# A change to a kernel

A Trainium2 kernel in raw Bass. Each change is traced through the code before it is run; then its result is given, and at the end why.

## The inputs

From the reference program:

~~~python
D_MODEL = 1024
BATCH = 1
SEQ = 1024
DEPTH = 2
DEC_BATCH = 1
DEC_SEQ = 32
PAST_LEN = 512
CHUNK = 64
ROPE_THETA = 10000.0
EPS = 1e-6
NEG_BIG = -1e30
LB_FLOOR = 1e-20
H_A = 6
DA = 32
DV_A = 64
H_B = 5
D_B = 64
H_I = 4
D_I = 64
TOPK_MAX = 256
H_C = 5
DK_C = 64
DV_C = 64
MIX = H_A * DV_A + H_B * D_B + H_C * DV_C
D_FF = 2816
CONV_W = 3
QB_A = 128
QB_B = CHUNK
IN_SIZES = (H_A * 2 * DA, H_A * 2 * DA, H_A * DV_A,
            H_B * D_B, H_B * D_B, H_B * D_B,
            H_I * D_I, D_I, H_I,
            H_C * DK_C, H_C * DK_C, H_C * DV_C, H_C * DV_C)
W_IN = int(sum(IN_SIZES))
IN_OFFSETS = tuple(int(o) for o in np.cumsum(IN_SIZES)[:-1])
kernel_name = "hymba_style_diff_dsa_hgrn2_streaming_step"
F32 = jnp.float32
_drawn_inputs = setup_inputs
def setup_inputs(seed: int = 0) -> dict:
    key = jax.random.key(seed)
    ks = jax.random.split(key, 25)
    def nrm(k, shape, scale):
        return scale * jax.random.normal(k, shape, F32)
    return {
        "x_prompt": nrm(ks[0], (BATCH, SEQ, D_MODEL), 1.0),
        "x_sample": nrm(ks[1], (DEC_BATCH, DEC_SEQ, D_MODEL), 1.0),
        "cache_a_k": nrm(ks[2], (DEPTH, DEC_BATCH, PAST_LEN, H_A, 2 * DA), 1.0),
        "cache_a_v": nrm(ks[3], (DEPTH, DEC_BATCH, PAST_LEN, H_A, DV_A), 1.0),
        "cache_b_k": nrm(ks[4], (DEPTH, DEC_BATCH, PAST_LEN, H_B, D_B), 1.0),
        "cache_b_v": nrm(ks[5], (DEPTH, DEC_BATCH, PAST_LEN, H_B, D_B), 1.0),
        "cache_b_kidx": nrm(ks[6], (DEPTH, DEC_BATCH, PAST_LEN, D_I), 1.0),
        "state_c": nrm(ks[7], (DEPTH, DEC_BATCH, H_C, DK_C, DV_C), 0.3),
        "state_ffn_conv": nrm(ks[8], (DEPTH, DEC_BATCH, CONV_W - 1, D_FF), 1.0),
        "norm1": 1.0 + nrm(ks[9], (DEPTH, D_MODEL), 0.02),
        "w_in": nrm(ks[10], (DEPTH, D_MODEL, W_IN), D_MODEL ** -0.5),
        "lam_q1": nrm(ks[11], (DEPTH, DA), 0.1),
        "lam_k1": nrm(ks[12], (DEPTH, DA), 0.1),
        "lam_q2": nrm(ks[13], (DEPTH, DA), 0.1),
        "lam_k2": nrm(ks[14], (DEPTH, DA), 0.1),
        "a_norm": 1.0 + nrm(ks[15], (DEPTH, DV_A), 0.02),
        "c_lower": nrm(ks[16], (DEPTH, H_C * DK_C), 0.1),
        "c_norm": 1.0 + nrm(ks[17], (DEPTH, DV_C), 0.02),
        "w_out": nrm(ks[18], (DEPTH, MIX, D_MODEL), 0.5 * MIX ** -0.5),
        "norm2": 1.0 + nrm(ks[19], (DEPTH, D_MODEL), 0.02),
        "ffn_up": nrm(ks[20], (DEPTH, D_MODEL, 2 * D_FF), D_MODEL ** -0.5),
        "ffn_conv_w": nrm(ks[21], (DEPTH, CONV_W, D_FF), CONV_W ** -0.5),
        "ffn_conv_b": nrm(ks[22], (DEPTH, D_FF), 0.01),
        "ffn_down": nrm(ks[23], (DEPTH, D_FF, D_MODEL), 0.5 * D_FF ** -0.5),
        "final_norm": 1.0 + nrm(ks[24], (D_MODEL,), 0.02),
    }
def setup_inputs(seed=0):
    import zlib
    import numpy as np
    out = dict(_drawn_inputs(seed))
    spreads = {}
    factors = {'state_c': 3.891,
     'lam_q2': 3.852,
     'lam_k2': 5.946,
     'a_norm': 7.896,
     'c_norm': 24.656,
     'norm2': 2.79,
     'ffn_conv_b': 8.0,
     'final_norm': 8.109,
     'cache_b_k': 2.905}
    for name, (base, spread) in spreads.items():
        noise = np.random.default_rng([zlib.crc32(name.encode()), seed]).standard_normal(out[name].shape)
        drawn = base * np.exp(spread * noise) if base else spread * noise
        out[name] = jnp.asarray(drawn.astype(out[name].dtype))
    for name, factor in factors.items():
        out[name] = (out[name] * factor).astype(out[name].dtype)
    return out
~~~

## The kernel

This version passes the check below. Parts that the changes do not touch are left out, as marked.

~~~python
import concourse.bass as bass
from concourse import mybir
from collections import namedtuple
from contextlib import ExitStack
F32 = mybir.dt.float32
ALU = mybir.AluOpType
ACT = mybir.ActivationFunctionType
AX = mybir.AxisListType.X
P = 128
L, DM, TP, TS, PAST = 2, 1024, 1024, 32, 512
T = TP + TS
KD = DM // P
HA, HB, HC, HI, D = 6, 5, 5, 4, 64
DFF = 2816
NF = DFF // P
EPS = 1e-6
NEG = -1e30
SENTINEL = -3e38
TOP_P, TOP_S = 256, (PAST + TS) // 4
HALF = TP // 2
C0 = (0, HALF + TS)
W = (HALF + TS, HALF)
GRP = (((0, 272), (272, 272)), ((0, 256), (256, 256)))
GMAX = 272
WMAX = 544
Unit = namedtuple("Unit", "slot col w nk key vt bias prompt")
UNITS = ([], [])
# ... lines 28 to 35 left out
NBIAS = 3328
R_IQ, R_IK, R_BQ, R_BK, R_CQ, R_CF, R_CG, R_IW, R_AQ, R_AK = 0, 256, 320, 640, 960, 1280, 1600, 1984, 2048, 2432
NPT = 22
FT = [(g, p, x) for g, ps in (("b", (0, 1, 3, 2)), ("a", (0, 1, 2))) for p in ps for x in range(2)]
FT += [("c", p, 0) for p in range(8)]
BUNDLES = []
# ... lines 42 to 44 left out
NB = len(BUNDLES)
BUNDLE_OF = [BUNDLES.index((g, p)) for g, p, x in FT]
ROPED = 7
C_AV, C_BV, C_CI, WN = 0, 384, 704, 1024
NCH, CW = 4, 256
SECTIONS = (("b", 8, (1, 2)), ("a", 14, (0,)), ("c", NPT, (3,)))
P_N1, P_N2, P_CONV, P_HIST, P_AG, P_CG, P_LI, PCOLS = 0, 8, 16, 104, 148, 149, 150, 152
LEVELS = (64, 32, 16, 8, 4, 2)
NL = 5
PARTS = ((0, 6), (6, 12), (12, 17), (17, 22))
HSLOTS = 8
NW, WSLOT, NRES, NTO = 3, 2048, 2, 2
SUM = KD - 2
QW, KW, VW = WMAX, 1056, 9 * P
Turn = namedtuple("Turn", "kind l h n p j g0 ng q")
TURNS, TILES, STAGE = [], [], {}
def _turn(kind, l, h, n=0, p=0, j=0, ng=1, load=None):
    g0 = TURNS[-1].g0 + TURNS[-1].ng if TURNS else 0
    if load is not None and load not in TILES[-NW:]:
        TILES.append(load)
    q = len(TILES) - 1 - TILES[::-1].index(load) if load is not None else -1
    TURNS.append(Turn(kind, l, h, n, p, j, g0, ng, q))
def _norm(l, h, which, j, direct=0):
    _turn("nsq", l, h, which, direct, j)
    _turn("nsc", l, h, which, direct, j, ng=0)
# ... lines 70 to 83 left out
def _added(kind, l, h, p, norm):
    for j in range(2):
        for n in range(KD):
            _turn(kind, l, h, n, p, j, load=(kind, l, h, n, p))
            if (n, j) == (2, 1):
                _norm(*norm, 0)
# ... lines 90 to 104 left out
def _finish(h):
    _norm(L, h, 2, 1)
    _turn("y", L, h, ng=0)
def _stage(name, make, *args):
    a = len(TURNS)
    make(*args)
    STAGE[name] = (a, len(TURNS))
# ... lines 112 to 115 left out
NG = TURNS[-1].g0 + TURNS[-1].ng
TILE_DONE = [max(t.g0 + t.ng for t in TURNS if t.q == q) for q in range(len(TILES))]
NORMS = [k for k, t in enumerate(TURNS) if t.kind == "nsq"]
PROJS = [(0, 0), (0, 1), (1, 0), (1, 1)]
LAST = {(t.kind, t.l, t.h, t.n, t.p): k for k, t in enumerate(TURNS)}
T_TURN = {(t.l, t.h, t.p, t.n): i for i, t in enumerate([t for t in TURNS if t.kind == "t"])}
ADDS = {k: i for i, k in enumerate([k for k, t in enumerate(TURNS) if t.kind in ("wo", "dn")])}
T_COUNT = {m: sum(1 for t in TURNS if t.kind == "t" and PROJS.index((t.l, t.h)) <= m) for m in range(4)}
def section_end(m, g):
    l, h = PROJS[m]
    return LAST["t", l, h, UNITS[h][-1].slot, [x for x in SECTIONS if x[0] == g][0][2][-1]] + 1
T_SECTION = {(m, g): sum(1 for t in TURNS[:section_end(m, g)] if t.kind == "t") for m in range(4) for g in "abc"}
B_SECTION = {g: max(r for r, x in enumerate(BUNDLES) if x[0] == g) for g in "abc"}
def groups_done(name):
    t = TURNS[STAGE[name][1] - 1]
    return t.g0 + t.ng
def stored(m, r):
    n = 0
    for i in range(m * NB + r + 1):
        if i % 2 == (m * NB + r) % 2:
            g, p = BUNDLES[i % NB]
            n += 1 if g == "c" else 3 if (g, p) == ("b", 3) else 2
    return 16 * n
Item = namedtuple("Item", "g pair hh unit first last")
HEADS = {"a": HA, "b": HB, "c": HC}
TILE_OF = {"a": (0, 1, 2), "c": (3, 4, 5), "b": (6, 7, 5)}
def _items(h):
    out = []
    for g in "ba":
        for pair in range(3):
            first, nh = len(out), min(2, HEADS[g] - 2 * pair)
            if g == "b":
                out += [Item(g, pair, hh, u, first, hh == nh - 1) for u in UNITS[h] for hh in range(nh)]
            else:
                out += [Item(g, pair, hh, u, first, True) for hh in range(nh) for u in UNITS[h]]
    return out
def half_of(it):
    return 1 if (it.g, it.pair) == ("b", 2) else it.hh
ITEMS = [_items(m % 2) for m in range(4)]
MAPS = {"a": 2, "b": 1}
I0, M0, G0, CB0, IV0 = [], [], [], [], []
# ... lines 157 to 169 left out
def kv_loads(m, j):
    if j >= 6:
        return 4 if m % 2 == 0 else 3
    return 7 if m % 2 == 0 else 5
def kv_loaded(m, j):
    jj = m * 9 + j
    return 16 * sum(kv_loads(i // 9, i % 9) for i in range(jj + 1) if i % 2 == jj % 2)
PICKS = [[u for u in UNITS[h] if u.nk > 2 * P] for h in range(2)]
ROUNDS = [[(TOP_P if u.prompt else TOP_S) // 8 for u in PICKS[h]] for h in range(2)]
BURST = 2
def _pick_steps(h):
    out = [("load", 0, 0), ("dots", 0, 0)]
    for y, r in enumerate(ROUNDS[h]):
        out += [("near", y, 0), ("far", y, 0)]
        n = -(-r // BURST)
        out += [("pick", y, z) for z in range(n)]
    return out
PICK_STEPS = [_pick_steps(h) for h in range(2)]
IX_LOADS = [7 + len(PICKS[0]), 5 + len(PICKS[1])]
CSTEPS = 10
MSTEPS = 4
HEAD_NORMS = ((("a", 0),), (("a", 1), ("c", 0)), (("a", 2), ("c", 1)), (("c", 2),))
NORM_PAIRS = [x for part in HEAD_NORMS for x in part]
NPAIR = len(NORM_PAIRS)
def pair_norm(m, g, pair):
    return NPAIR * m + NORM_PAIRS.index((g, pair))
def pair_norm_before(m, g, pair):
    if pair:
        return pair_norm(m, g, pair - 1) + 1
    return pair_norm(m - 1, g, 2) + 1 if m else 0
def turn_time(t):
    wide = GRP[t.h][t.j][1] / 1000
    if t.kind in ("y", "nsc"):
        return 0
    if t.kind == "nsq":
        return 4 if t.p else 2
    return 3 if t.kind == "t" else 13.3 * wide * (5.5 / 8 if t.kind == "dn" else 1)
# ... lines 207 to 234 left out
LAG = 6
def step_groups(m):
    items = ITEMS[m]
    firsts = sorted({it.first for it in items})
    out = ["b"]
    for s in range(len(items) + 3):
        g = items[min(s, len(items) - 1)].g
        if s - 3 in firsts and s > 3:
            g = max(g, "bac"[(firsts.index(s - 3) + 1) // 3], key="bac".index)
        out.append(g)
    return out
# ... lines 246 to 249 left out
        for i, (pe, act, dve, wait) in enumerate(step_times(kind, m)):
# ... lines 251 to 271 left out
def turns_of(*names):
    return [i for n in names for i in range(*STAGE[n])]
LEAD = 22
_first, _last = turns_of("P00", "P01"), turns_of("P11", "F10", "Y0")
STEPS = [(kind, m) for m in range(4) for kind in "XBCM"]
PLAN = "".join((
# ... lines 278 to 283 left out
class Lane:
    def __init__(self, eng):
        self.eng, self.passed = eng, {}
    def wait_ge(self, sem, n):
        if n > self.passed.get(id(sem), 0):
            self.passed[id(sem)] = n
            self.eng.wait_ge(sem, n)
class Chain:
    def __init__(self, lane, sem):
        self.lane, self.sem, self.n = lane, sem, 0
    def __call__(self, ins):
        self.n += 1
        ins.then_inc(self.sem, 1)
        self.lane.wait_ge(self.sem, self.n)
PROJ_BEFORE = (1, 2, 3, 3)
WO_DONE = [max(t.g0 + t.ng for t in TURNS if t.kind == "wo" and (t.l, t.h) == PROJS[m]) for m in range(4)]
DN_DONE = {(m, p): max(t.g0 + t.ng for t in TURNS if t.kind == "dn" and (t.l, t.h) == PROJS[m] and t.p == p)
           for m in range(4) for p in range(len(PARTS))}
def build(nc, io):
    ctx = ExitStack()
    with ctx:
        def sb(name, shape):
            return ctx.enter_context(nc.sbuf_tensor(name, shape, F32))
        def sem(name):
            return ctx.enter_context(nc.semaphore(name))
        ident, mean, hmean = sb("ident", [P, P]), sb("mean", [P, P]), sb("hmean", [P, P])
        lmask, bmask = sb("lmask", [P, NL, 32]), sb("bmask", [P, 4, 32])
# ... lines 311 to 324 left out
        stout, carry = sb("stout", [P, 2, 3, D]), sb("carry", [P, 3, D])
        bias = sb("bias", [P, NBIAS])
        heads = sb("heads", [P, 4, WMAX])
        kv = sb("kv", [P, 2, QW + KW + VW])
        scr = sb("scr", [P, 5120])
        PS = ctx.enter_context(nc.psum_tensor("PS", [P, 8, 512], F32))
        projT, projN = io["projT"], io["projN"]
# ... lines 332 to 338 left out
        zb = work_d[:, 6536:7082]
        s_const, s_mean = sem("s_const"), sem("s_mean")
        s_x = [[sem(f"s_x{h}{k}") for k in range(KD)] for h in range(2)]
        s_pre_exp, s_pre_sum, s_set = sem("s_pre_exp"), sem("s_pre_sum"), sem("s_set")
        s_w = [sem(f"s_w{i}") for i in range(NW)]
        s_mm, s_ea, s_res = sem("s_mm"), sem("s_ea"), sem("s_res")
        s_sq, s_acc, s_xn = sem("s_sq"), sem("s_acc"), sem("s_xn")
        s_tab, s_roped = sem("s_tab"), sem("s_roped")
        s_st = [sem("s_st0"), sem("s_st1")]
        s_to = [sem(f"s_to{i}") for i in range(NTO)]
        s_conv, s_th, s_h, s_tail, s_y = sem("s_conv"), sem("s_th"), sem("s_h"), sem("s_tail"), sem("s_y")
        d_self, d_own = sem("d_self"), sem("d_own")
        x_in, x_dots, x_relu, x_acc, x_bias = sem("x_in"), sem("x_dots"), sem("x_relu"), sem("x_acc"), sem("x_bias")
        s_kv = [sem("s_kv0"), sem("s_kv1")]
        s_sc, s_ng, s_ex, s_cb, s_iv = sem("s_sc"), sem("s_ng"), sem("s_ex"), sem("s_cb"), sem("s_iv")
        s_tr, s_pc, s_pv, s_o = sem("s_tr"), sem("s_pc"), sem("s_pv"), sem("s_o")
        c_s0, c_eg, c_x, c_ln, c_b = sem("c_s0"), sem("c_eg"), sem("c_x"), sem("c_ln"), sem("c_b")
        c_d, c_e, c_m, c_tk, c_kt = sem("c_d"), sem("c_e"), sem("c_m"), sem("c_tk"), sem("c_kt")
        c_su, c_st, c_pr, c_at, c_bk = sem("c_su"), sem("c_st"), sem("c_pr"), sem("c_at"), sem("c_bk")
        c_o, c_out, c_so = sem("c_o"), sem("c_out"), sem("c_so")
        m_in, m_sq, m_mn, m_ln = sem("m_in"), sem("m_sq"), sem("m_mn"), sem("m_ln")
        m_ri, m_th, s_ct = sem("m_ri"), sem("m_th"), sem("s_ct")
        def q_of(j):
            return kv[:, j % 2, 0:QW]
        def k_of(j):
            return kv[:, j % 2, QW:QW + KW]
        def v_of(j):
            return kv[:, j % 2, QW + KW:].rearrange("p (i c) -> p i c", c=P)
        def wtile(q, i, width=P):
            return wring[:, q % NW, i * width:(i + 1) * width]
        def weights_in(pe, q):
            pe.wait_ge(s_w[q % NW], 16 * (q // NW + 1))
        def dbank(g):
            return 6 + g % 2
        def bank_free(pe, g):
            pe.wait_ge(s_ea, max(0, g - 1))
        def xcols(h, c, cw):
            return slice(C0[h] + c, C0[h] + c + cw)
        def cols_of(t):
            if t.kind == "t":
                return UNITS[t.h][t.n].col, UNITS[t.h][t.n].col + UNITS[t.h][t.n].w
            return GRP[t.h][t.j][0], sum(GRP[t.h][t.j])
        def norms_before(k):
            return sum(1 for i in NORMS if i < k)
        def norm_of(k):
            t = TURNS[k]
            return max(i for i, z in enumerate(NORMS) if z < k and TURNS[z].h == t.h and (t.kind in ("t", "y") or TURNS[z].j == t.j))
        def last_user(k):
            a, b = cols_of(TURNS[k])
            return max([x.g0 + x.ng for x in TURNS[:k] if x.kind in ("f", "t", "a", "g") and cols_of(x)[0] < b and cols_of(x)[1] > a] + [0])
        def bbank(s, u):
            return 2 * (s % 2) if u.nk > 512 else s % 4
        def abank(s, u, x):
            return 2 * x if u.nk > 512 else 2 * (s % 2) + x
# ... lines 393 to 395 left out
        def pair_rows(g, pair):
            return D * min(2, HEADS[g] - 2 * pair)
        def square_of(kk, c, cw):
            return heads[:, kk // 2, GMAX * (kk % 2):GMAX * (kk % 2) + cw]
        def idx_views(h):
            nk = 544 if h == 0 else TP
            w, kw = W[h], KW if h == 0 else TP
            a = 2 * w
            b = a + kw
            c = b + 2 * nk
            return (scr[:, 0:a].rearrange("p (r t) -> p r t", r=2), scr[:, a:b],
                    scr[:, b:c].rearrange("p (r t) -> p r t", r=2), scr[:, c:c + nk])
        def soft(s, m):
            return scr[:, (2 * (s % 2) + m) * 1024:(2 * (s % 2) + m + 1) * 1024]
        pt = scr[:, 4096:5120].rearrange("p (i c) -> p i c", c=P)
        pt2 = scr[:, 3072:4096].rearrange("p (i c) -> p i c", c=P)
        def pt_of(it):
            return pt2 if it.g == "b" and it.hh else pt
        xl = scr[:, 0:3264].rearrange("p (i t) -> p i t", i=6)
        eb = scr[:, 3264:4352].rearrange("p (i t) -> p i t", i=2)
        bcum = scr[:, 4352:4896]
        md = scr[:, 3264:3904].rearrange("p (t c) -> p t c", t=4)
        ad = scr[:, 3904:4032].rearrange("p (t c) -> p t c", t=4)
        mds = scr[:, 4032:4192]
        qe, kd = bias[:, 0:544], bias[:, 544:1088]
        at_ = bias[:, 1088:2112].rearrange("p (h t c) -> p h t c", h=2, t=4)
        kdT = bias[:, 2112:2752].rearrange("p (t c) -> p t c", c=P)
        st = bias[:, 2752:3072].rearrange("p (t c) -> p t c", c=D)
        ats = bias[:, 3072:3136].rearrange("p (h c) -> p h c", h=2)
        cs0 = bias[:, 3136:3328].rearrange("p (g c) -> p g c", g=3)
        def sync_program(sp):
            sp.eng.dma_start(mean[:], io["mean"]).then_inc(s_mean, 16)
            for k in range(KD):
                sp.eng.dma_start(xT[:, k, 0:W[0]], io["xT"][k * P:(k + 1) * P, 0:W[0]]).then_inc(s_x[0][k], 16)
            def load_rest():
                for t, name in ((par, "params"), (fgain, "fgain"), (clow, "clow"), (ident, "ident"), (lmask, "lmask"), (bmask, "bmask"),
                                (hmean, "hmean")):
                    sp.eng.dma_start(t[:], io[name]).then_inc(s_const, 16)
                sp.eng.dma_start(scr[:, 0:256].rearrange("p (l c) -> p l c", l=L), io["lam"]).then_inc(s_const, 16)
                for k in range(KD):
                    sp.eng.dma_start(xT[:, k, C0[1]:T], io["xT"][k * P:(k + 1) * P, C0[1]:T]).then_inc(s_x[1][k], 16)
            def load_tile(q):
                kind, l, h, n, p = TILES[q]
                if q >= NW:
                    sp.wait_ge(s_mm, TILE_DONE[q - NW])
                if kind == "dn":
                    a, b = PARTS[p]
                    src = io["wd"][l, n, :, a * P:b * P]
                else:
                    src = {"f": lambda: io["wf"][l, n], "t": lambda: io["wn"][l, p], "wo": lambda: io["wo"][l, n],
                           "u": lambda: io["wu"][l, n]}[kind]()
                sp.eng.dma_start(wring[:, q % NW, 0:src.shape[1]], src).then_inc(s_w[q % NW], 16)
            def store_bundle(m, l, h, r):
                g, p = BUNDLES[r]
                s = (m * NB + r) % 2
                cols = slice(C0[h], C0[h] + W[h])
                if g == "c":
                    sp.wait_ge(s_ea, TURNS[LAST["f", l, h, 2 * ROPED + p, 0]].g0 + 1)
# ... lines 454 to 464 left out
            def store_rows(l, h, p, slot):
                i = T_TURN[l, h, p, slot]
                u = UNITS[h][slot]
                k = next(k for k, t in enumerate(TURNS) if (t.kind, t.l, t.h, t.p, t.n) == ("t", l, h, p, slot))
                sp.wait_ge(s_ea, TURNS[k].g0 + 1)
                r0 = C0[h] + u.col
                sp.eng.dma_start(projN[l, r0:r0 + u.w, p * CW:(p + 1) * CW], tout[:u.w, i % NTO, :]).then_inc(s_to[i % NTO], 16)
# ... lines 472 to 504 left out
            for i in range(NTO):
                sp.wait_ge(s_to[i], 16 * len([x for x in T_TURN.values() if x % NTO == i]))
            sp.wait_ge(c_so, 16 * HC * 4)
        def dense_tensor(pe):
            for k, t in enumerate(TURNS):
# ... lines 510 to 556 left out
            def dots(y, pr):
                u = PICKS[h][y]
                n = ndots + 4 * y + 2 * pr
                pe.wait_ge(x_relu, n)
                for a in range(0, u.nk, 512):
                    b = min(u.nk, a + 512)
                    for hh in range(2):
                        r = slice(D * hh, D * hh + D)
                        mm = nc.tensor.matmul(PS[:u.w, 2 * hh + a // 512, 0:b - a], iq[r, pr, u.col:u.col + u.w],
                                              ik[r, u.key + a:u.key + b], start=True, stop=True)
                        if b == u.nk:
                            mm.then_inc(x_dots, 1)
# ... lines 569 to 580 left out
        def att_tensor(pe, m):
# ... lines 582 to 615 left out
            def turned(s, z):
# ... lines 617 to 621 left out
                else:
                    pe.wait_ge(s_iv, IV0[m][s] + 1)
                pe.wait_ge(s_pc, G0[m][s] + z)
                for kt in range(4 * z, min(4 * z + 4, -(-u.nk // P))):
# ... lines 626 to 665 left out
        def head_means(pe, m, part):
            for g, p in HEAD_NORMS[part]:
                n = pair_norm(m, g, p)
                pw = pair_rows(g, p)
                pe.wait_ge(m_sq, n + 1)
                for z, (c, cw) in enumerate(GRP[m % 2]):
                    mm = nc.tensor.matmul(PS[:pw, mean_bank[g] + z, 0:cw], hmean[:pw, :pw], root_of[g][:pw, c:c + cw], start=True, stop=True)
                mm.then_inc(m_mn, 1)
        def hgrn_tensor(pe, m):
            h = m % 2
            for g in range(3):
                N, j, nh = 3 * m + g, 9 * m + 6 + g, 2 if g < 2 else 1
                zq, kk_, v = q_of(j), k_of(j), v_of(j)
                def pair(dst, lhs, rhs, sc, tc, w):
                    return nc.tensor.matmul(dst, lhs[:, sc:sc + w], rhs[:, tc:tc + w], start=True, stop=True)
# ... lines 681 to 695 left out
                for step in range(CSTEPS):
# ... lines 697 to 719 left out
                    elif step in (5, 6, 7):
# ... lines 721 to 725 left out
                        if step == 7:
                            if h == 0:
                                pe.wait_ge(c_st, N + 1)
                                for z in range(2, 7):
                                    for hh in range(nh):
                                        r = slice(D * hh, D * hh + D)
                                        lhs, rhs = (xl[r, z], xl[r, z]) if z < 6 else (kk_[r], zq[r])
                                        mm = pair(PS[0:32, 4 + hh, 32 * (z - 2):32 * (z - 1)], lhs, rhs, HALF, HALF, TS)
                            mm.then_inc(c_pr, 1)
                    elif step == 8:
                        pe.wait_ge(c_at, N + 1)
                        pe.wait_ge(c_bk, N + 1)
                        pe.wait_ge(c_st, N + 1)
# ... lines 739 to 753 left out
        def merge_tensor(pe, m):
            for step in range(MSTEPS):
                if step == 1:
                    head_means(pe, m, 3)
                yield
        def dense_scalar(act):
            pending = None
            for k, t in enumerate(TURNS):
# ... lines 762 to 772 left out
                elif t.kind == "nsc":
                    z = TURNS[k - 1]
                    act.wait_ge(s_xn, KD * (norms_before(k) - 1))
                    act.wait_ge(s_mm, z.g0 + 1)
                    nc.scalar.activation(inv[:, c:c + cw], PS[:, dbank(z.g0), 0:cw], ACT.Sqrt, bias=epst[:]).then_inc(s_ea, 1)
                elif t.kind in ("wo", "dn"):
                    i = ADDS[k]
# ... lines 780 to 782 left out
                elif t.kind == "f":
                    m = PROJS.index((t.l, t.h))
                    g, p, x = FT[t.n]
                    R = m * NB + BUNDLE_OF[t.n]
# ... lines 787 to 796 left out
                elif t.kind in ("a", "g"):
                    m = PROJS.index((t.l, t.h))
                    U = m * NF + t.n
# ... lines 800 to 851 left out
        def idx_scalar(act, m):
# ... lines 853 to 855 left out
            def relu(y, pr):
                u = PICKS[h][y]
                for hh in range(2):
                    n = ndots + 4 * y + 2 * pr + hh
                    act.wait_ge(x_dots, n + 1)
                    act.wait_ge(x_acc, max(0, n - 1))
                    src = PS[:u.w, 2 * hh:2 * hh + 2, :].rearrange("p b w -> p (b w)")[:, 0:u.nk]
                    nc.scalar.activation(rl[:u.w, hh, 0:u.nk], src, ACT.Relu, scale=D ** -0.5 * HI ** -0.5).then_inc(x_relu, 1)
            for what, y, z in PICK_STEPS[h]:
                if what == "load":
# ... lines 866 to 889 left out
        def att_scalar(act, m):
# ... lines 891 to 908 left out
            def copies(s, z):
                g, pair, hh, u, first, last = items[s]
                if 512 * z >= u.nk:
                    return
                act.wait_ge(s_pv, I0[m] + s - (hh if g == "b" else 0))
                act.wait_ge(s_tr, G0[m][s] + z + 1)
                n = min(4 * z + 4, -(-u.nk // P)) - 4 * z
                kw = min(P, u.nk - 512 * z)
                src = PS[:kw, 4, 0:n * P].rearrange("p (t w) -> p t w", w=P)
                nc.scalar.activation(pt_of(items[s])[:kw, 4 * z:4 * z + n, 0:u.w], src[:, :, 0:u.w], ACT.Copy).then_inc(s_pc, 1)
            def output(s):
                g, pair, hh, u, first, last = items[s]
                if not last:
                    return
                act.wait_ge(s_pv, I0[m] + s + 1)
                if m:
                    act.wait_ge(s_mm, WO_DONE[m - 1])
                both = s - hh if g == "b" else s
                r = slice(D * half_of(items[both]), D * half_of(items[s]) + D)
                nc.scalar.activation(catT[r, TILE_OF[g][pair], u.col:u.col + u.w], PS[r, 5, 0:u.w], ACT.Copy).then_inc(s_o, s + 1 - both)
# ... lines 929 to 944 left out
        def head_squares(act, m, part):
            for g, p in HEAD_NORMS[part]:
                pw, w = pair_rows(g, p), W[m % 2]
                act.wait_ge(s_ct, pair_norm_before(m, g, p))
                nc.scalar.activation(root_of[g][:pw, 0:w], catT[:pw, TILE_OF[g][p], 0:w], ACT.Square).then_inc(m_sq, 1)
                if g == "c":
                    act.wait_ge(m_in, 16 * (3 * m + p + 1))
                    nc.scalar.activation(gate_th[:pw, 0:w], gate[:pw, 0:w], ACT.Tanh, scale=0.5).then_inc(m_th, 1)
        def head_logs(act, m, part):
            for g, p in HEAD_NORMS[part]:
                pw, (c, cw) = pair_rows(g, p), GRP[m % 2][0]
                act.wait_ge(m_mn, pair_norm(m, g, p) + 1)
                dst = root_of[g][:pw, 0:2 * cw].rearrange("p (z w) -> p z w", z=2)
                nc.scalar.activation(dst, PS[:pw, mean_bank[g]:mean_bank[g] + 2, 0:cw], ACT.Ln, bias=epst[:pw]).then_inc(m_ln, 1)
        def head_roots(act, m, part):
            for g, p in HEAD_NORMS[part]:
                part_ = root_of[g][:pair_rows(g, p), 0:W[m % 2]]
                act.wait_ge(m_ln, pair_norm(m, g, p) + 1)
                nc.scalar.activation(part_, part_, ACT.Exp, scale=-0.5).then_inc(m_ri, 1)
        def load_gate(act, m, p):
            l, h = PROJS[m]
            pw, r0 = pair_rows("c", p), R_CG + P * p
            act.wait_ge(s_ct, pair_norm_before(m, "c", p))
            act.eng.dma_start(gate[:pw, 0:W[h]], projT[l, r0:r0 + pw, C0[h]:C0[h] + W[h]]).then_inc(m_in, 16)
        def hgrn_scalar(act, m):
# ... lines 970 to 975 left out
            for g in range(3):
# ... lines 977 to 979 left out
                for step in range(CSTEPS):
# ... lines 981 to 992 left out
                    elif step < 7:
                        if step == 3:
                            act.wait_ge(c_tk, N + 1)
                            src = PS[:, 4, :].rearrange("p (t c) -> p t c", c=P)[:, :, 0:pw]
                            ins = nc.scalar.activation(kdT[:, 0:4, 0:pw], src, ACT.Copy)
                            if h == 0:
                                ins = nc.scalar.activation(kdT[:TS, 4, 0:pw], PS[:TS, 5, 0:pw], ACT.Copy)
# ... lines 1000 to 1002 left out
                        if step == 2:
                            head_roots(act, m, g)
                            act.wait_ge(c_b, N + 1)
                            nc.scalar.activation(ebl[:pw, 0:4], bcum[:pw, 0:HALF].rearrange("p (i w) -> p i w", w=P)[:, :, P - 1], ACT.Exp)
                            if h == 0:
                                nc.scalar.activation(ebl[:pw, 4:5], bcum[:pw, WMAX - 1:WMAX], ACT.Exp)
                        for i in (2 * step - 4, 2 * step - 3):
                            ww = HALF if i in (2, 3) else w
                            buf = eb[:pw, i % 2, 0:ww]
                            if i == 1:
                                nc.scalar.activation(buf, bcum[:pw, 0:w], ACT.Exp).then_inc(c_e, 1)
                            else:
                                act.wait_ge(c_d, 9 * N + (1 if i == 0 else i))
                                nc.scalar.activation(buf, buf, ACT.Exp).then_inc(c_e, 1)
                    elif step == 8:
                        act.wait_ge(c_at, N + 1)
                        for hh in range(nh):
                            src = PS[:, 2 * hh:2 * hh + 2, :].rearrange("p b (t c) -> p (b t) c", c=256)
                            nc.scalar.activation(at_[0:64, hh, :, 64:128], src[0:64, :, 0:64], ACT.Copy)
                            nc.scalar.activation(at_[0:32, hh, :, 32:64], src[0:32, :, 64:96], ACT.Copy)
                            ins = nc.scalar.activation(at_[64:96, hh, :, 96:128], src[64:96, :, 64:96], ACT.Copy)
                        ins.then_inc(c_bk, 1)
                    elif step == 9:
                        act.wait_ge(c_o, N + 1)
                        tile = TILE_OF["c"][g]
                        ins = nc.scalar.activation(catT[:pw, tile, 0:HALF], PS[:pw, 5, 0:HALF], ACT.Copy, scale=0.5)
                        if h == 0:
                            ins = nc.scalar.activation(catT[:pw, tile, HALF:w], PS[:pw, 0, 0:TS], ACT.Copy, scale=0.5)
                        ins.then_inc(c_out, 1)
                        if g == 0:
                            load_pair(act, m, 8)
                        act.wait_ge(c_st, N + 1)
                        for hh in range(nh):
                            act.eng.dma_start(io["stateC"][l, 2 * g + hh, :, 1 - h, :], stout[D * hh:D * hh + D, h, g, :]).then_inc(c_so, 16)
                    yield
        def merge_scalar(act, m):
            for step in range(MSTEPS):
                if step == 0:
                    act.wait_ge(c_out, 3 * m + 3)
                    head_squares(act, m, 3)
                elif step == 2:
                    head_logs(act, m, 3)
                    head_roots(act, m, 3)
                yield
        def dense_vector(dve, step):
            pending = None
            def product():
                l, h, n, U = pending
                dve.wait_ge(s_th, U + 1)
                width = W[h] + (2 if h == 0 else 0)
                step(nc.vector.scalar_tensor_tensor(zb[:, 0:width], ab[:, n % 2, 2:2 + width], 1.0, zb[:, 0:width], ALU.add, ALU.mult))
                m = PROJS.index((l, h))
                gone = [p for p, (a, b) in enumerate(PARTS) if a <= n - HSLOTS < b]
# ... lines 1056 to 1062 left out
            for k, t in enumerate(TURNS):
# ... lines 1064 to 1076 left out
                elif t.kind == "g" and t.j == 1:
                    n, s = t.n, t.n % 2
                    U = PROJS.index((t.l, t.h)) * NF + n
# ... lines 1080 to 1091 left out
                    step(nc.vector.scalar_tensor_tensor(zb[:, 0:w], ab[:, s, 1:1 + w], cw[:, 1:2], zb[:, 0:w], ALU.mult, ALU.add))
                    nc.vector.scalar_tensor_tensor(zb[:, 0:w], ab[:, s, 0:w], cw[:, 0:1], zb[:, 0:w], ALU.mult, ALU.add).then_inc(s_conv, 1)
                    pending = (t.l, t.h, n, U)
                yield
        def idx_vector(dve, step, m):
# ... lines 1097 to 1105 left out
            for what, y, z in PICK_STEPS[h]:
                u = PICKS[h][y]
                wk = work[:u.w, 0:u.nk]
                if what in ("near", "far"):
                    for hh in range(2):
# ... lines 1111 to 1117 left out
                        else:
                            dve.wait_ge(x_acc, n)
                            nc.vector.scalar_tensor_tensor(wk, rl[:u.w, hh, 0:u.nk], iw[:u.w, u.slot, i:i + 1], wk, ALU.mult, ALU.add).then_inc(x_acc, 1)
                    if what == "far":
                        dve.wait_ge(x_acc, n + 1)
# ... lines 1123 to 1132 left out
        def att_vector(dve, step, m):
# ... lines 1134 to 1156 left out
            def combine(s):
                g, pair, hh, u, first, last = items[s]
                i = s % 4
                if g == "b":
                    dve.wait_ge(s_ex, M0[m][s] + 1)
                    step(nc.vector.reciprocal(rs[:u.w, i, 0:1], sums[:u.w, i, 0:1]))
                    p0 = soft(s, 0)[:u.w, 0:u.nk]
                    nc.vector.tensor_scalar(p0, p0, rs[:u.w, i, 0:1], None, ALU.mult).then_inc(s_iv, 1)
                    return
                dve.wait_ge(s_ex, M0[m][s] + 2)
# ... lines 1167 to 1169 left out
                step(nc.vector.tensor_scalar(p1, p1, rs[:u.w, i, 1:2], None, ALU.mult))
                nc.vector.scalar_tensor_tensor(p0, p0, rs[:u.w, i, 0:1], p1, ALU.mult, ALU.add).then_inc(s_cb, 1)
            yield
            for s in range(len(items) + 3):
# ... lines 1174 to 1178 left out
        def head_apply(dve, step, m, g, p):
            l, h = PROJS[m]
            pw, w = pair_rows(g, p), W[h]
            x, n = catT[:pw, TILE_OF[g][p], 0:w], pair_norm(m, g, p)
            gain = hgain[:pw, l, "ac".index(g):"ac".index(g) + 1]
            if g == "c":
                dve.wait_ge(m_th, 3 * m + p + 1)
                y = gate[:pw, 0:w]
                step(nc.vector.scalar_tensor_tensor(y, gate_th[:pw, 0:w], 1.0, y, ALU.add, ALU.mult))
            dve.wait_ge(m_ri, n + 1)
            ins = nc.vector.scalar_tensor_tensor(x, x, gain, root_of[g][:pw, 0:w], ALU.mult, ALU.mult)
            if g == "c":
                step(ins)
                ins = nc.vector.tensor_tensor(x, x, y, ALU.mult)
            ins.then_inc(s_ct, 1)
        def hgrn_vector(dve, step, m):
            l, h = PROJS[m]
            for g in range(3):
                N, j, nh = 3 * m + g, 9 * m + 6 + g, 2 if g < 2 else 1
                pw, w = D * nh, W[h]
                zq, zf = q_of(j)[:pw, 0:w], k_of(j)[:pw, 0:w]
                b = bcum[:pw]
                sg, x2 = xl[:pw, 1, 0:w], xl[:pw, 2, 0:w]
                def halves(a, hw, ww):
                    z = a[:, 0:ww].rearrange("p (i x w) -> p i x w", x=2, w=hw)
                    return z[:, :, 0, :], z[:, :, 1, :]
                def diff(i):
                    e = eb[:pw, i % 2]
                    if i >= 2:
                        dve.wait_ge(c_m, 10 * N + i - 1)
                    if i == 0:
                        bt = b[:, 0:HALF].rearrange("p (i w) -> p i w", w=P)
                        ins = nc.vector.tensor_tensor(e[:, 0:HALF].rearrange("p (i w) -> p i w", w=P),
                                                      bt[:, :, P - 1:P].to_broadcast([pw, 4, P]), bt, ALU.subtract)
                        if h == 0:
                            ins = nc.vector.tensor_tensor(e[:, HALF:w], b[:, w - 1:w].to_broadcast([pw, TS]), b[:, HALF:w], ALU.subtract)
                    elif i < 8:
                        hw, ww = LEVELS[i - 2], HALF if i < 4 else w
                        b0, b1 = halves(b, hw, ww)
                        e0, e1 = halves(e, hw, ww)
                        ref = b0[:, :, hw - 1:hw].to_broadcast([pw, ww // (2 * hw), hw])
                        nc.vector.tensor_tensor(e0, ref, b0, ALU.subtract)
                        ins = nc.vector.tensor_tensor(e1, b1, ref, ALU.subtract)
                    else:
                        bt = b[:, 0:w].rearrange("p (i w) -> p i w", w=2)
                        ref = bt[:, :, 0:1].to_broadcast([pw, w // 2, 2])
                        et = e[:, 0:w].rearrange("p (i w) -> p i w", w=2)
                        ins = nc.vector.tensor_tensor(et, *((bt, ref) if i == 8 else (ref, bt)), ALU.subtract)
# ... lines 1227 to 1243 left out
                for s in range(CSTEPS):
# ... lines 1245 to 1272 left out
                    if s == 5:
                        dve.wait_ge(c_su, N + 1)
                        dve.wait_ge(c_so, 16 * HC * max(0, m - 1))
                        if h == 0:
                            dve.wait_ge(c_o, max(0, N - 3))
                        for t in range(4):
                            src = carry[:pw, g, :] if t == 0 else st[:pw, t, :]
                            dst = st[:pw, t + 1, :] if t < 3 else (carry if h == 0 else stout[:, 1])[:pw, g, :]
                            su = PS[:pw, 4, D * t:D * t + D]
                            if h == 0 and t == 0:
                                ins = nc.vector.tensor_copy(dst, su)
                            else:
                                ins = nc.vector.scalar_tensor_tensor(dst, src, ebl[:pw, t:t + 1], su, ALU.mult, ALU.add)
                            if t < 3:
                                step(ins)
                        if h == 0:
                            step(ins)
                            dve.wait_ge(c_s0, 32 * (l + 1))
                            ins = nc.vector.scalar_tensor_tensor(stout[:pw, 0, g, :], cs0[:pw, g, :], ebl[:pw, 4:5], PS[:pw, 4, 4 * D:5 * D],
                                                                 ALU.mult, ALU.add)
                        ins.then_inc(c_st, 1)
                    elif s in (2, 3) and s - 2 < len(HEAD_NORMS[g]):
                        head_apply(dve, step, m, *HEAD_NORMS[g][s - 2])
                    elif s == 7:
                        dve.wait_ge(c_pr, N + 1)
                        for hh in range(nh):
                            src = PS[:, 2 * hh:2 * hh + 2, :].rearrange("p b (t c) -> p (b t) c", c=256)[:, :, 96:256]
                            lm = lmask[:].rearrange("p l w -> p (l w)").unsqueeze(1).to_broadcast([P, 4, NL * 32])
                            step(nc.vector.tensor_tensor(md, src, lm, ALU.mult))
                            step(nc.vector.tensor_reduce(ad, md.rearrange("p t (l w) -> p t w l", w=32), AX, ALU.add))
                            ins = nc.vector.tensor_tensor(at_[:, hh].rearrange("p t (j w) -> p t j w", w=32),
                                                          ad.unsqueeze(2).to_broadcast([P, 4, 4, 32]),
                                                          bmask[:].unsqueeze(1).to_broadcast([P, 4, 4, 32]), ALU.mult)
                            if hh < nh - 1 or h == 0:
                                step(ins)
                            if h == 0:
                                step(nc.vector.tensor_tensor(mds[:TS], PS[:TS, 4 + hh, 0:NL * 32], lmask[:TS].rearrange("p l w -> p (l w)"), ALU.mult))
                                ins = nc.vector.tensor_reduce(ats[:TS, hh, :], mds[:TS].rearrange("p (l w) -> p w l", w=32), AX, ALU.add)
                                if hh < nh - 1:
                                    step(ins)
                        ins.then_inc(c_at, 1)
                    yield
        def merge_vector(dve, step, m):
            for s in range(MSTEPS):
                if s == 3:
                    head_apply(dve, step, m, *HEAD_NORMS[3][0])
                yield
        def pool_program(pool):
            own = Chain(pool, d_own)
            for k, t in enumerate(TURNS):
                if t.kind in ("wo", "dn"):
# ... lines 1324 to 1326 left out
                    pool.wait_ge(s_xn, KD * norms_before(k))
                    nc.gpsimd.tensor_tensor(x, x, res[:, i % NRES, 0:cw], ALU.add).then_inc(s_res, 1)
                    if t.kind == "wo" or t.p == 3:
                        total, here = xn[:, SUM, c:c + cw], xn[:, SUM + 1, c:c + cw]
# ... lines 1331 to 1334 left out
                        else:
                            own(nc.gpsimd.tensor_tensor(here, x, x, ALU.mult))
                            ins = nc.gpsimd.tensor_tensor(total, total, here, ALU.add)
                            if t.n == KD - 1:
                                ins.then_inc(s_acc, 1)
# ... lines 1340 to 1359 left out
                own(nc.gpsimd.tensor_tensor(x1, x1, sin, ALU.mult))
                nc.gpsimd.tensor_tensor(y2, y2, x1, ALU.add).then_inc(s_roped, 1)
        def both(turns, steps):
            for x in PLAN:
                next(turns if x == "d" else steps)
        with nc.Block() as block:
            @block.sync
            def _(sp):
                sync_program(Lane(sp))
            @block.gpsimd
            def _(eng):
                pool_program(Lane(eng))
            @block.tensor
            def _(eng):
                pe = Lane(eng)
                make = {"X": idx_tensor, "B": att_tensor, "C": hgrn_tensor, "M": merge_tensor}
                pe.wait_ge(s_mean, 16)
                both(dense_tensor(pe), (None for kind, m in STEPS for _ in make[kind](pe, m)))
            @block.scalar
            def _(eng):
                act = Lane(eng)
                make = {"X": idx_scalar, "B": att_scalar, "C": hgrn_scalar, "M": merge_scalar}
                act.wait_ge(s_pre_sum, 1)
                lam2 = scr[:, 256:260].rearrange("p (l m) -> p l m", l=L)
                nc.scalar.activation(lower[:], lower[:], ACT.Exp)
                nc.scalar.activation(lam2, lam2, ACT.Exp).then_inc(s_pre_exp, 1)
                both(dense_scalar(act), (None for kind, m in STEPS for _ in make[kind](act, m)))
            @block.vector
            def _(eng):
# ... lines 1389 to 1399 left out
                step(nc.vector.tensor_tensor(prod, lam[:, :, :, 0, :], lam[:, :, :, 1, :], ALU.mult))
                nc.vector.tensor_reduce(lam2, prod, AX, ALU.add).then_inc(s_pre_sum, 1)
                step(nc.vector.tensor_tensor(hgain[:, :, 0], par[:, :, P_AG], par[:, :, P_LI + 1], ALU.mult))
                step(nc.vector.tensor_scalar(hgain[:, :, 1], par[:, :, P_CG], 0.5, None, ALU.mult))
# ... lines 1404 to 1416 left out
def kernel(**inputs):
# ... lines 1418 to 1452 left out
    def tiles(w, width):
        l_, k_, n_ = w.shape
        return w.reshape(l_, k_ // P, P, n_ // width, width).transpose(0, 3, 2, 1, 4).reshape(l_, n_ // width, P, -1)
# ... lines 1456 to 1458 left out
    def table(width):
        inv = (10000.0 ** (-np.arange(0, width, 2, dtype=np.float32).astype(np.float64) / width)).astype(np.float32)
        ang = (pos[None, :] * inv[:, None]).astype(np.float32).astype(np.float64)
        return [np.tile(x, (2 * P // width, 1)).astype(np.float32) for x in (np.cos(ang), np.sin(ang))]
    s_, t_ = np.arange(32)[:, None], np.arange(32)[None, :]
    lm = [((s_ // (2 * h) == t_ // (2 * h)) & (s_ % (2 * h) < h) & (t_ % (2 * h) >= h)) for h in (16, 8, 4, 2)]
    lm.append((s_ // 2 == t_ // 2) & (s_ <= t_))
    lmask = np.tile(np.stack(lm, axis=1), (4, 1, 1)).astype(np.float32)
    bmask = np.repeat((np.arange(P)[:, None] // 32 == np.arange(4)[None, :])[:, :, None], 32, axis=2).astype(np.float32)
    def per_feature(x, k):
        return x.reshape(L, k, P).transpose(0, 2, 1)
# ... lines 1470 to 1480 left out
    def cached(k, heads):
        return a[k][:, 0].reshape(L, PAST, heads * D).transpose(0, 2, 1)
    def cached_v(k, heads):
        return a[k][:, 0].reshape(L, PAST // P, P, heads * D).transpose(0, 2, 1, 3)
# ... lines 1485 to 1495 left out
    io = {k[3:]: nc.dram_tensor(k, v.shape, F32, kind="ExternalInput").ap() for k, v in arrays.items()}
    io.update({k: nc.dram_tensor("out_" + k, v, F32, kind="ExternalOutput").ap() for k, v in outs.items()})
# ... lines 1498 to 1501 left out
    def group(m):
        n = len(cols[m])
        rows = lambda r0, h: pT[:, r0:r0 + h * D][:, :, cols[m]].reshape(L, h, D, n).transpose(0, 3, 1, 2)[:, None]
        vals = lambda c0, h: pN[:, cols[m], c0:c0 + h * D].reshape(L, 1, n, h, D)
        tail = tl[:, :, :, 2 * m:2 * m + 2].transpose(0, 3, 2, 1).reshape(L, 1, 2, DFF)
        return (rows(R_AK, HA), vals(C_AV, HA), rows(R_BK, HB), vals(C_BV, HB), rows(R_IK, 1)[:, :, :, 0],
                sC[:, None, :, :, m], tail)
    return (y[:, cols[0]].T[None], y[:, cols[1]].T[None]) + group(0) + group(1)
~~~

## The check

Each version is built for the chip and then run in the instruction-level simulator with its race detector on. The run must end, and the outputs must be finite and agree with the reference within bounds. A version can fail by a data race, a semaphore race, a deadlock, NaN or inf, wrong values, a read of memory that it has not written, or a refusal by the build. The simulator fills memory that was never written with NaN and refuses most reads of bytes that still belong to an earlier tile.

## Change 1, to the kernel above

~~~diff
--- before.py
+++ after.py
@@ -355,6 +355,7 @@
         c_s0, c_eg, c_x, c_ln, c_b = sem("c_s0"), sem("c_eg"), sem("c_x"), sem("c_ln"), sem("c_b")
         c_d, c_e, c_m, c_tk, c_kt = sem("c_d"), sem("c_e"), sem("c_m"), sem("c_tk"), sem("c_kt")
         c_su, c_st, c_pr, c_at, c_bk = sem("c_su"), sem("c_st"), sem("c_pr"), sem("c_at"), sem("c_bk")
+        c_zero = sem("c_zero")
         c_o, c_out, c_so = sem("c_o"), sem("c_out"), sem("c_so")
         m_in, m_sq, m_mn, m_ln = sem("m_in"), sem("m_sq"), sem("m_mn"), sem("m_ln")
         m_ri, m_th, s_ct = sem("m_ri"), sem("m_th"), sem("s_ct")
@@ -1015,7 +1016,8 @@
                                 act.wait_ge(c_d, 9 * N + (1 if i == 0 else i))
                                 nc.scalar.activation(buf, buf, ACT.Exp).then_inc(c_e, 1)
                     elif step == 8:
-                        act.wait_ge(c_at, N + 1)
+                        act.wait_ge(c_pr, N + 1)
+                        act.wait_ge(c_zero, m + 1)
                         for hh in range(nh):
                             src = PS[:, 2 * hh:2 * hh + 2, :].rearrange("p b (t c) -> p (b t) c", c=256)
                             nc.scalar.activation(at_[0:64, hh, :, 64:128], src[0:64, :, 0:64], ACT.Copy)
@@ -1193,6 +1195,8 @@
             ins.then_inc(s_ct, 1)
         def hgrn_vector(dve, step, m):
             l, h = PROJS[m]
+            dve.wait_ge(s_iv, IV0[m][-1])
+            nc.vector.memset(at_, 0.0).then_inc(c_zero, 1)
             for g in range(3):
                 N, j, nh = 3 * m + g, 9 * m + 6 + g, 2 if g < 2 else 1
                 pw, w = D * nh, W[h]
@@ -1300,9 +1304,9 @@
                             lm = lmask[:].rearrange("p l w -> p (l w)").unsqueeze(1).to_broadcast([P, 4, NL * 32])
                             step(nc.vector.tensor_tensor(md, src, lm, ALU.mult))
                             step(nc.vector.tensor_reduce(ad, md.rearrange("p t (l w) -> p t w l", w=32), AX, ALU.add))
-                            ins = nc.vector.tensor_tensor(at_[:, hh].rearrange("p t (j w) -> p t j w", w=32),
-                                                          ad.unsqueeze(2).to_broadcast([P, 4, 4, 32]),
-                                                          bmask[:].unsqueeze(1).to_broadcast([P, 4, 4, 32]), ALU.mult)
+                            for i in range(4):
+                                r = slice(32 * i, 32 * i + 32)
+                                ins = nc.vector.tensor_copy(at_[r, hh, :, r], ad[r])
                             if hh < nh - 1 or h == 0:
                                 step(ins)
                             if h == 0:
~~~

### Trace

1. The hunks, in order.
   - A new semaphore `c_zero` is declared.
   - `hgrn_scalar` step 8 swaps `c_at >= N + 1` for `c_pr >= N + 1` and `c_zero >= m + 1`. It touches PS banks 0–3 and `at_`.
   - `hgrn_vector` now opens with a wait on `s_iv` and a memset of `at_` (`bias[:, 1088:2112]`), which increments `c_zero`.
   - In step 7 the masked full-width product into `at_[:, hh]` becomes four `tensor_copy` calls, one per 32-partition quadrant, from `ad` to the diagonal blocks.

2. Does `c_zero` count correctly? One memset runs per m, so the values are 1, 2, 3, 4. ACT waits for 1 at m=0 (N=0,1,2), 3 at m=2 and 4 at m=3 (N=9..11). VectorE is the only incrementer, and the memset precedes `c_at` in its program. ACT waits for nothing that depends on ACT's own step 8, so there is no cycle.

3. Can the memset destroy live bias data? `turned` waits `s_iv` at `IV0[m][s] + 1`, so `IV0[m][s]` is the count before item s. The last items are kind "a", which increment `s_cb`. `IV0[m][-1]` therefore covers every "b" reciprocal-scale of m, and those increments come from VectorE itself. The memset also follows every `combine` of `att_vector`, each of which waits `s_ex`, so the exponentials have consumed the scores. Part of `scores` and `maxima` is left out. The printed order shows no bias reader later than that.

4. Is the memset legal and inside its region? `at_` covers columns 1088–2111, beside `kd` (544–1087) and `kdT` (from 2112). It is fp32 SBUF, 2·4·128 = 1024 elements per partition, so no neighbour is touched.

5. Does the zero persist for g = 0, 1, 2? Old code rewrote all 128 columns for each hh, with `bmask` making zeros off the diagonal. New writes go to:
   - diagonal: rows 32i..32i+31, columns 32i..32i+31;
   - ACT: rows 0–63 columns 64–127, rows 0–31 columns 32–63, rows 64–95 columns 96–127.

   These sets are disjoint. The remaining blocks, such as rows 32–63 columns 0–31, stay zero from the memset. For i=2, `at_[64:96, hh, :, 64:96]` and `ad[64:96]` are both [32, 4, 32], the values the mask product gave. Values agree.

6. Does any reader of `at_` get ahead? PE step 8 waits both `c_at` and `c_bk`. The increment sits on the last VectorE instruction, and the ScalarE and VectorE queues are strict FIFO. The earlier copies end with `step(ins)` on the i=3 copy when hh < nh-1 or h == 0; otherwise that copy carries `c_at`. For the next N, `c_pr` rises on a later PE matmul, and PE matmuls complete in order, so the old reads of `at_` are over. This write-after-read hazard is closed by `c_pr`.

7. What else did the removed `c_at` wait order? VectorE step 7 waits `c_pr >= N + 1` and reads `PS[:, 2 * hh:2 * hh + 2, :]`, columns 96–255 of each 256, on all four quadrants. ACT step 8 reads the same banks, columns 0–95, in quadrants 0, 1 and 2. Formerly ACT started only after `c_at`, so after VectorE's last PSUM read. Now both start on the same `c_pr`, and `c_zero` was raised long before.

8. Trip m=0, g=0, N=0: `c_pr` = 1 releases VectorE into the `md` multiply on banks 0–1 (hh=0) and ACT into `src[0:64, :, 0:64]` on banks 0–1. No wait lies between them. Next, hh=1 pairs them on banks 2–3. At N=2, nh=1, banks 0–1 meet again, and N=11 is the same. Partitions 0–31, 32–63 and 64–95 are shared.

9. Do disjoint columns save it? The Trainium skill's PSUM page says the bank in a quadrant is the unit, not the address. Two different engines there at once raise `PSUM_COLLISION`, with ScalarE reads against VectorE reads named and disjoint columns included; readers then mostly get wrong data. No printed line orders the pair. What remains uncertain is whether the check reports two reads.

10. Are the remaining places sound? ACT step 9 still waits `c_o`, which follows PE's `c_at` and `c_bk` waits, so banks 0–5 are not reused early.

11. Weighing: zeros, counts and `at_` ordering close. The unordered ACT and VectorE use of PS banks 0–3 occurs at every N with nothing to separate it, and ranks first. The forecast is a PSUM bank conflict, with a pass possible if read pairs are not tracked.

Verdict before the run: it fails with a data race (chance of passing: 36 in 100).

### Result

The version failed with a data race.

~~~text
PsumBankConflict: PSUM bank conflict (core 0): Activation READ(PS) and the earlier DVE READ(PS) both use PSUM bank 0, partitions 0-31, and nothing orders them: the earlier instruction is DVE instruction #702 and engine Activation is only synchronized with DVE instructions through #701.
Prior Instruction I-23623 : DVE TensorTensor wait:S[c_pr]>=1 out=[dt.float32@scr_set+3264:[[5120, 128], [1, 640]]] in=[dt.float32@PS_set+96:[[4096, 128], [256, 4], [1, 160]], dt.float32@lmask_set:[[160, 128], [0, 4], [1, 160]]] op=AluOpType.mult  update:S[d_self]++1
Current Instruction I-17757 : ACT Activation wait:S[c_zero]>=1 out=[dt.float32@bias_set+1152:[[3328, 64], [128, 4], [1, 64]]] in=[dt.float32@PS_set:[[4096, 64], [256, 4], [1, 64]], 0, 1, 0] func=ActivationFunctionType.Copy 
~~~

## Trying a fix

Steps 7 to 9 found this fault. DVE #702 is the `md` multiply reading `PS_set+96`; the Activation copy into `bias_set+1152` reads bank 0 after `c_pr` and `c_zero` only. ACT needs, for each `hh`, proof that this multiply finished.

~~~diff
--- before.py
+++ after.py
@@ -356,5 +356,5 @@
         c_d, c_e, c_m, c_tk, c_kt = sem("c_d"), sem("c_e"), sem("c_m"), sem("c_tk"), sem("c_kt")
         c_su, c_st, c_pr, c_at, c_bk = sem("c_su"), sem("c_st"), sem("c_pr"), sem("c_at"), sem("c_bk")
-        c_zero = sem("c_zero")
+        c_zero, c_rd = sem("c_zero"), sem("c_rd")
         c_o, c_out, c_so = sem("c_o"), sem("c_out"), sem("c_so")
         m_in, m_sq, m_mn, m_ln = sem("m_in"), sem("m_sq"), sem("m_mn"), sem("m_ln")
@@ -1021,4 +1021,5 @@
                         for hh in range(nh):
                             src = PS[:, 2 * hh:2 * hh + 2, :].rearrange("p b (t c) -> p (b t) c", c=256)
+                            act.wait_ge(c_rd, HC * m + 2 * g + hh + 1)
                             nc.scalar.activation(at_[0:64, hh, :, 64:128], src[0:64, :, 0:64], ACT.Copy)
                             nc.scalar.activation(at_[0:32, hh, :, 32:64], src[0:32, :, 64:96], ACT.Copy)
@@ -1308,4 +1309,6 @@
                                 r = slice(32 * i, 32 * i + 32)
                                 ins = nc.vector.tensor_copy(at_[r, hh, :, r], ad[r])
+                                if i == 0:
+                                    ins.then_inc(c_rd, 1)
                             if hh < nh - 1 or h == 0:
                                 step(ins)
~~~

The i=0 copy follows the `step` waits on multiply and reduction, so `c_rd` proves that head's PSUM reads ended. ACT may copy banks 0-1 while VectorE reads banks 2-3. Five increments per m match `HC * m + 2 * g + hh + 1`, and no increment depends on ACT's step 8. The other two conflicts, on hh=1 and later N, close alike. The residual risk is a left-out reader of `bias` that the memset overtakes. Chance of passing: 86 in 100.

The patched version passed the check.

The run confirms that `c_rd` orders the pair and that the counts hold in the simulator; the patched version was not run on a chip. The fault is cured. Each head's ScalarE copies lose their overlap with its multiply, reduction and first `tensor_copy`. "no increment depends on ACT's step 8" is too broad: PE waits for that step's `c_bk` before it raises the next trip's `c_pr`. "`c_rd` proves that head's PSUM reads ended" is too broad as well: it holds for banks `2 * hh` and `2 * hh + 1`, but when h == 0 the `mds` multiply reads bank `4 + hh` after the increment. ScalarE's step 8 does not touch that bank. The `bias` risk concerned left-out lines.

## Why change 1 failed

The deciding rule is the PSUM page of the Trainium skill: the unit is bank and quadrant, reads against reads and disjoint columns included. Before the change, `c_at` rose after VectorE's last read of these banks and kept ScalarE's reads behind it. The page measured error 1004 and mostly wrong read data where such accesses overlap in time, so on a chip this version would risk both; this kernel on a chip is not run.

The trace in hindsight. The forecast of a bank conflict was right. Step 7 decided it by listing what the removed `c_at` wait had ordered, and step 8 ran the first trip to banks 0-1. Step 9's open doubt, "whether the check reports two reads", is settled: it does. Step 2's "ACT waits for nothing that depends on ACT's own step 8" is too broad: a later trip's `c_pr` depends on the earlier trip's `c_bk`. That dependence runs forward, so its conclusion of no cycle stands. Step 3 leaned on left-out lines for the score readers, as it said, and for the filling of `IV0`, which it did not say. Step 6 carried completion of the unsignalled copies on "strict FIFO"; the patched version keeps those copies and passes the check, but no run tests that point alone.

To carry over. When a consumer's wait is moved to an earlier semaphore, list every PSUM access the old one also ordered, reads included, and compare by bank and quadrant rather than by column.
